# Bidirectional gated delta-rule and attention mixer with gated, layer-normalised output

A Trainium2 kernel in Tile, and a series of changes to it. Each change is traced through the code, then its result is given.

Weights stream in as chunks of up to 1,024 columns: `prep` loads one by DMA, splits it into a high part `wh` on ScalarE and a low part `wl` on VectorE, and `mm3` sums three matmuls into a PSUM tile. `mixer` runs the projections while the delta-rule and attention work waits as generators in `fg` and `bg`, which `slot` advances after each row tile of a chunk's matmuls. `tail` computes the output projection, a layer norm, a gated second product and a second layer norm over `y`, whose two row halves `t` and eight 512-column blocks `g` go to `self.out`. In the last norm `out` scales a block by `rs[t]` and adds `q`, a matmul of `lt[t]` with `rows[:, g]` that carries the mean and bias terms. Data dependencies are tracked per tile and turned into semaphores, `keep_in_program_order` fixes the order of the matmuls, and `issue_after` queues work behind a chosen instruction.

## The inputs

The reference program's inputs, by name, type and shape:

~~~text
x: float32 [1, 256, 4096]
p: float32 [1, 1, 256, 256]
w_in: float32 [1, 4096, 14400]
conv_w: float32 [1, 5, 4096]
a_log: float32 [1, 2, 16]
dt_bias: float32 [1, 2, 16]
gdn_norm_w: float32 [1, 128]
w_out: float32 [1, 4096, 4096]
ln1_g: float32 [1, 4096]
ln1_b: float32 [1, 4096]
w_ple_gate: float32 [1, 4096, 4096]
w_ple_up: float32 [1, 256, 4096]
ln2_g: float32 [1, 4096]
ln2_b: float32 [1, 4096]
~~~

## The kernel

This version passes the check below. Parts that the changes do not touch are left out, as marked.

~~~python
from contextlib import ExitStack
from functools import partial
import numpy as np
import concourse.bass as bass
import concourse.tile as tile
from concourse import mybir
F32 = mybir.dt.float32
F32R = mybir.dt.float32r
I32 = mybir.dt.int32
AF = mybir.ActivationFunctionType
ALU = mybir.AluOpType
AX = mybir.AxisListType
PSUM = bass.MemoryType.PSUM
P = 128
SEQ = 256
D = 4096
KT = D // P
NC = 512
KC = 2
NCH = KT // KC
NPAIR = 4
ALPHA = float(2.0 ** 0.25)
ISQ = float(128.0 ** -0.5)
L2_EPS = 1e-6
RMS_EPS = 1e-6
LN_EPS = 1e-5
PACE = 1.35
LAG = 2
def _const_layout():
    off, o = {}, 0
    for name, n in (
        ("ident", 128), ("m1", 256), ("m2", 256), ("lnc", 512), ("cos", 256), ("sin", 256),
        ("up32", 32), ("i32", 32), ("quad", 4), ("one", 2),
    ):
        off[name] = (o, n)
        o += n
    return off, o
COFF, CLEN = _const_layout()
def _constants():
    i = np.arange(P)
    c = {}
    c["ident"] = np.eye(P)
    c["m1"] = np.concatenate([i[:, None] > i[None, :], i[:, None] < i[None, :]], 1)
    c["m2"] = np.concatenate([i[:, None] <= i[None, :], i[:, None] >= i[None, :]], 1)
    s = np.arange(SEQ)
    dist = np.abs(s[:, None] - s[None, :])
    cnt = (dist <= 64) * 1 + (dist % 4 == 0) * 1 + (dist % 16 == 0) * 1
    lnc = np.where(cnt > 0, np.log(np.maximum(cnt, 1)), -1e30)
    c["lnc"] = lnc.reshape(2, P, SEQ).transpose(1, 0, 2).reshape(P, 2 * SEQ)
    half = 64
    inv = np.float32(1.0) / (np.float32(10000.0) ** (np.arange(half, dtype=np.float32) / np.float32(half)))
    ang = s.astype(np.float32)[:, None] * inv[None, :].astype(np.float32)
    cos, sin = np.cos(ang), np.sin(ang)
    c["cos"] = np.concatenate([cos, cos], 1).reshape(2, P, P).transpose(1, 0, 2).reshape(P, 2 * P)
    c["sin"] = np.concatenate([-sin, sin], 1).reshape(2, P, P).transpose(1, 0, 2).reshape(P, 2 * P)
    k = np.arange(32)
    c["up32"] = i[:, None] % 32 < k[None, :]
    c["i32"] = i[:, None] % 32 == k[None, :]
    c["quad"] = i[:, None] // 32 == np.arange(4)[None, :]
    c["one"] = np.ones((P, 2))
    return np.ascontiguousarray(np.concatenate([np.asarray(c[n], np.float32) for n in COFF], 1))
class Kernel:
    def __init__(self, tc, a, out):
        self.tc, self.nc, self.a, self.out = tc, tc.nc, a, out
        self.fg, self.bg = [], []
        self.dmas, self.whs, self.wls, self.drop = [], [], [], ()
        self.free, self.used, self.ready = [None] * 3, [], []
    def mmul(self, out, **kw):
        self.tc.keep_in_program_order(self.nc.tensor.matmul(out, **kw))
    def mm3(self, out, l, r, start=True, stop=True):
        self.mmul(out, lhsT=l[0], rhs=r[0], start=start, stop=False)
        self.mmul(out, lhsT=l[0], rhs=r[1], start=False, stop=False)
        self.mmul(out, lhsT=l[1], rhs=r[0], start=False, stop=stop)
    def trans(self, out, in_, ident):
        self.tc.keep_in_program_order(self.nc.tensor.transpose(out, in_, ident))
    def slot(self):
        for q in (self.fg, self.bg):
            if not q:
                continue
            q[0][1] -= 1
            while q and q[0][1] <= 0:
                try:
                    q[0][1] = next(q[0][0])
                except StopIteration:
                    q.pop(0)
            if self.fg:
                break
    def later(self, gen, q=None):
        (self.bg if q is None else q).append([gen, 1])
    def drain(self):
        while self.bg or self.fg:
            self.slot()
    def prep(self):
        self.free += self.used
        self.used.clear()
        if not self.wq:
            return
        place = self.free.pop(0)
        src, shape = self.wq.pop(0)
        nc = self.nc
        raw = self.wp.tile([P, KC * NC], F32, tag="raw", name="raw", bufs=3)
        if place is None:
            wh = self.wp.tile([P, KC * NC], F32R, tag="wh", name="wh", bufs=3)
            wl = self.wp.tile([P, KC * NC], F32R, tag="wl", name="wl", bufs=3)
        else:
            wh = self.xp.tile([P, KC * NC], F32R, tag=f"xh{place}", name="wh")
            wl = self.xp.tile([P, KC * NC], F32R, tag=f"xl{place}", name="wl")
        n = shape[0] * shape[1]
        raw, wh, wl = raw[:, :n], wh[:, :n], wl[:, :n]
        self.dmas.append(nc.sync.dma_start(raw, src).ins)
        self.whs.append(nc.scalar.copy(wh, raw).ins)
        self.wls.append(nc.vector.tensor_tensor(wl, raw, wh.bitcast(F32), op=ALU.subtract).ins)
        m = shape[1]
        self.ready.append((place, [w.rearrange("p (k n) -> p k n", n=m) for w in (wh, wl)]))
    def chunk(self):
        self.fill()
        return self.take()
    def paced(self):
        with ExitStack() as s:
            for q in (self.dmas, self.whs, self.wls):
                s.enter_context(self.tc.issue_after(q[-1]))
            return s.pop_all()
    def fill(self):
        while self.wq and self.free + self.used:
            self.prep()
    def take(self):
        place, w = self.ready.pop(0)
        if place not in self.drop:
            self.used.append(place)
        return w
    def mm(self, accs, w, lhs, kts, first, last, ts=(0, 1), n=slice(0, NC)):
        wh, wl = w
        for j, kt in enumerate(kts):
            for t in ts:
                self.mm3(accs[t][:, n], lhs(kt, t), (wh[:, j, n], wl[:, j, n]),
                         first and j == 0, last and j == len(kts) - 1)
            self.slot()
    def group(self, lhs, accs=None, chunks=range(NCH), first=True, last=True, hook=None):
        accs = accs or self.accs()
        chunks = list(chunks)
        for c in chunks:
            self.mm(accs, self.chunk(), lhs, [2 * c, 2 * c + 1],
                    first and c == chunks[0], last and c == chunks[-1])
            if hook:
                hook(c)
        return accs
    def accs(self):
        return [self.pa.tile([P, NC], F32, tag="acc", name="acc") for _ in range(2)]
    def ps(self, *dims):
        t = self.pm.tile([P, NC], F32, tag="mx", name="mx")
        if len(dims) == 2:
            return t.rearrange("p (a b) -> p a b", b=dims[1])[:, :dims[0]]
        if len(dims) == 3:
            return t.rearrange("p (a b c) -> p a b c", b=dims[1], c=dims[2])[:, :dims[0]]
        return t
    def split(self, h, l, src):
        self.nc.scalar.copy(h, src)
        self.nc.vector.tensor_tensor(l, src, h.bitcast(F32), op=ALU.subtract)
    def rsqrt(self, x, n, pool, name="rs"):
        nc = self.nc
        tile = lambda k, dt=F32: pool.tile([P, n], dt, tag=name + k, name=name + k, bufs=2)
        hi, y0, t, t2, y1, r = tile("i", I32), tile("y", I32), tile("t"), tile("u"), tile("f"), tile("r")
        V = nc.vector
# ... lines 164 to 174 left out
    def cst(self, name, *dims):
        o, n = COFF[name]
        t = self.consts[:, o:o + n]
        if len(dims) == 2:
            return t.rearrange("p (a b) -> p a b", b=dims[1])
        if len(dims) == 3:
            return t.rearrange("p (a b c) -> p a b c", b=dims[1], c=dims[2])
        return t
    def gates(self, ab):
        nc, cp, sp = self.nc, self.cp, self.mp
        tmp = sp.tile([P, 512], F32, tag="th", name="g_tmp", bufs=2)
# ... lines 186 to 190 left out
        self.g = cp.tile([P, 2, 2, 16], F32, name="g")
        self.beta = cp.tile([P, 2, 2, 16], F32, name="beta")
        g2 = self.g.rearrange("p t d h -> p t (d h)")
        b2 = self.beta.rearrange("p t d h -> p t (d h)")
        V = nc.vector
# ... lines 196 to 216 left out
        self.gh = cp.tile([P, 2, 2, 16], F32R, name="gh")
        self.gl = cp.tile([P, 2, 2, 16], F32R, name="gl")
        self.split(self.gh, self.gl, self.g)
        self.m1r = cp.tile([P, 2, P], F32R, name="m1r")
# ... lines 221 to 228 left out
        self.E = cp.tile([P, 4, 16], F32, name="E")
        self.nEd = cp.tile([P, 2, 16], F32, name="nEd")
# ... lines 231 to 233 left out
    def conv_silu(self, nat, base, i, dst):
# ... lines 235 to 240 left out
        cv = mp.tile([P, 2, SEQ], F32, tag="cv", name="cv", bufs=1)
# ... lines 242 to 251 left out
        th = mp.tile([P, 2, SEQ], F32, tag="th", name="th", bufs=2)
# ... lines 253 to 255 left out
    def gdn_kq(self, st, p, nat):
        nc, mp = self.nc, self.mp
        m2 = self.cst("m2", 2, P)
        st.kq = [mp.tile([P, 2, 2, SEQ], F32R, tag=f"kq{i}", name="kq", bufs=1) for i in range(2)]
        sq = mp.tile([P, 2, 2, P], F32, tag="Q", name="sq", bufs=2)
        S = mp.tile([P, 2, 2, 2], F32, tag="st_S", name="st_S", bufs=2)
# ... lines 262 to 264 left out
        for kh in range(2):
            kqT = mp.tile([P, 2, SEQ], F32, tag="S", name="kqT", bufs=2)
# ... lines 267 to 270 left out
        for kh in range(2):
            hl = [x[:, kh] for x in st.kq]
            kd = mp.tile([P, 2, P], F32, tag="kd", name="kd", bufs=2)
            ko = [
                mp.tile([P, 2, 2, P], F32R, tag="koh", name="koh", bufs=2),
                mp.tile([P, 2, 2, P], F32R, tag=f"o{kh}", name="kol", bufs=1)]
            kqm = mp.tile([P, 2, 2, P], F32, tag="kqm", name="kqm", bufs=2)
# ... lines 278 to 288 left out
            dg = mp.tile([P, 2, P], F32, tag="b32", name="dg", bufs=1)
# ... lines 290 to 295 left out
        S = S.rearrange("p a b c -> p (a b c)")
# ... lines 297 to 299 left out
        st.vsc = mp.tile([P, 2, 2, 2], F32, tag="st_v", name="st_v", bufs=2)
        nc.vector.scalar_tensor_tensor(st.vsc.rearrange("p a b c -> p (a b c)"), S, 0.5, rs, op0=ALU.mult, op1=ALU.mult)
        r2 = mp.tile([P, 2, 2, 2], F32, tag="st_r2", name="st_r2", bufs=2)
        nc.vector.tensor_tensor(r2.rearrange("p a b c -> p (a b c)"), rs, rs, op=ALU.mult)
        st.rq = mp.tile([P, 2, 2, 2], F32, tag="st_q", name="st_q", bufs=2)
        nc.vector.tensor_scalar(st.rq.rearrange("p a b c -> p (a b c)"), rs, ISQ, None, op0=ALU.mult)
        st.c = mp.tile([P, 2, 2, 4], F32, tag="st_c", name="st_c", bufs=2)
# ... lines 307 to 311 left out
        st.ce = mp.tile([P, 2, 4], F32, tag="st_ce", name="st_ce", bufs=2)
# ... lines 313 to 315 left out
    def gdn_v(self, st, p, nat):
        nc, mp = self.nc, self.mp
        ident = self.cst("ident")
        st.V = mp.tile([P, 2, 4, P], F32, tag="V", name="V", bufs=1)
        for kh in range(2):
            vT = mp.tile([P, 2, SEQ], F32, tag="S", name="vT", bufs=2)
# ... lines 322 to 329 left out
    def delta(self, st, p, os_):
        nc, mp = self.nc, self.mp
        m2 = self.cst("m2", 2, P)
        KH = range(2)
# ... lines 334 to 337 left out
        for kh in KH:
            for d in range(2):
                G = mp.tile([P, 2, 2, 2, P], F32R, tag=("X", "Y")[d], name="G", bufs=2)
# ... lines 341 to 347 left out
        F, B, Q = [], [], []
        for kh in KH:
            fb = mp.tile([P, 2, 4, P], F32, tag="fb", name="fb", bufs=2)
# ... lines 351 to 361 left out
        b32 = mp.tile([P, 2, 4, 32], F32, tag="b32", name="b32", bufs=1)
        bs = mp.tile([P, 2, 8, 32], F32, tag="bs", name="bs", bufs=1)
        z = mp.tile([P, 2, 8, 32], F32, tag="z", name="z", bufs=1)
        r = mp.tile([P, 2, 8, 32], F32, tag="r", name="r", bufs=1)
        cr = mp.tile([P, 2, 8, 32], F32, tag="cr", name="cr", bufs=1)
# ... lines 367 to 384 left out
        for kh in KH:
            Q.append(mp.tile([P, 2, 4, P], F32, tag="Q", name="Q", bufs=2))
# ... lines 387 to 405 left out
        X = [mp.tile([P, 4, 2, P], F32, tag="X", name="X", bufs=2) for kh in KH]
        Y = [mp.tile([P, 4, 2, P], F32, tag="Y", name="Y", bufs=2) for kh in KH]
# ... lines 408 to 420 left out
        def runs(x, i):
            v = x[:, i]
            return bass.AP(tensor=v.tensor, offset=v.offset, ap=[list(v.ap[0]), [64, 2], [160, 2], [1, 32]])
        halves = lambda x, i: x[:, i].rearrange("p d (a c) -> p (d a) c", a=2)[:, 0:4:3]
        sub = lambda x, n: x.rearrange("p (a b c) -> p a b c", b=2, c=32) if n == 32 else x.rearrange("p (a c) -> p a c", a=2)
        for n, pick in ((32, runs), (64, halves)):
            S = []
            for kh in KH:
# ... lines 429 to 431 left out
                S.append(mp.tile([P, 4, P], F32, tag="S", name="S", bufs=2))
# ... lines 433 to 454 left out
        DH = [(d, h) for d in range(2) for h in range(2)]
        wa, us = [], []
        for kh in KH:
# ... lines 458 to 460 left out
            wa.append(mp.tile([P, 2, 2, P], F32, tag="X", name="wa", bufs=2))
            us.append([mp.tile([P, 2, 2, P], F32R, tag=tag, name="us", bufs=2) for tag in ("fb", "kqm")])
# ... lines 463 to 472 left out
        for kh in KH:
# ... lines 474 to 477 left out
            vb.append(mp.tile([P, 2, 2, P], F32, tag="S", name="vb", bufs=2))
            o = mp.tile([P, 2, 2, P], F32, tag=f"o{kh}", name="o", bufs=1)
# ... lines 480 to 488 left out
        for kh in KH:
# ... lines 490 to 492 left out
            wb.append(mp.tile([P, 2, 2, P], F32, tag="kqm", name="wb", bufs=2))
# ... lines 494 to 505 left out
    def gdn_rest(self, st, p):
        nc, mp = self.nc, self.mp
        ident = self.cst("ident")
        ms = mp.tile([P, 2, 2, 2], F32, tag="ms", name="ms", bufs=2)
        os_ = []
        yield from self.delta(st, p, os_)
        for kh in range(2):
            sq = mp.tile([P, P], F32, tag="sqo", name="sqo", bufs=2)
# ... lines 514 to 517 left out
        t1 = mp.tile([P, 2, 2, 2], F32, tag="f_t", name="f_t", bufs=1)
        f = mp.tile([P, 2, 2, 2], F32, tag="f_f", name="f_f", bufs=1)
# ... lines 520 to 528 left out
        yt = mp.tile([P, 4, SEQ], F32, tag="V", name="yt", bufs=1)
# ... lines 530 to 547 left out
    def keep(self, i, yt):
        if i % 4 < 3:
            self.nc.sync.dma_start(self.yd[i], yt.rearrange("p a b -> p (a b)"))
        else:
            self.ylast[i] = yt
    def zgate(self, accs, zs):
        nc = self.nc
        for t in range(2):
            th = self.mp.tile([P, 2 * SEQ], F32, tag="th", name="thz", bufs=2)
            nc.scalar.activation(th, accs[t], AF.Tanh, scale=0.5)
            nc.vector.scalar_tensor_tensor(zs[:, t], th, 1.0, accs[t], op0=ALU.add, op1=ALU.mult)
            yield 1
    def rope(self, accs, dst):
        nc = self.nc
        cos, sin = self.cst("cos", 2, P), self.cst("sin", 2, 2, 64)
        for t in range(2):
            x = accs[t].rearrange("p (h d) -> p h d", d=P)
            d = dst[:, t].rearrange("p (h d) -> p h d", d=P)
            tmp = self.mp.tile([P, 4, P], F32, tag="th", name="rtmp", bufs=2)
# ... lines 567 to 573 left out
    def att_T(self, st, nat, name, scale):
        nc = self.nc
        ident = self.cst("ident")
        hl = [self.mp.tile([P, 4, SEQ], F32R, tag=tag, name=name + "T", bufs=2) for tag in ("fb", "Y")]
# ... lines 578 to 588 left out
    def att_scores(self, st):
# ... lines 590 to 592 left out
        st.vs = [mp.tile([P, 2, NC], F32R, tag=f"kq{i}", name="vs", bufs=1) for i in range(2)]
        self.split(*st.vs, st.v)
        st.pt = []
        st.den = mp.tile([P, 4, 2], F32, tag="den", name="den", bufs=2)
        def scores(h):
            ps = self.ps(2, SEQ)
            for t in range(2):
                self.mm3(ps[:, t], [x[:, h, t * P:(t + 1) * P] for x in st.q], [x[:, h] for x in st.k])
            sm = mp.tile([P, 2, SEQ], F32, tag="S", name="sm", bufs=2)
            nm = mp.tile([P, 2], F32, tag="nm", name="nm", bufs=2)
            nc.vector.tensor_tensor(sm, ps, lnc, op=ALU.add)
            nc.vector.tensor_reduce(nm, sm, axis=AX.X, op=ALU.max, negate=True)
            for t in range(2):
                nc.scalar.activation(sm[:, t], sm[:, t], AF.Exp, bias=nm[:, t:t + 1], accum_out=st.den[:, h, t:t + 1])
            return sm
        sms = []
        for h in range(5):
# ... lines 610 to 612 left out
            if h:
# ... lines 614 to 617 left out
                if h % 2:
                    pp = [mp.tile([P, 2, 2, SEQ], F32R, tag=tag, name="pT", bufs=2) for tag in "XQ"]
# ... lines 620 to 623 left out
    def att_av(self, st, b):
# ... lines 625 to 627 left out
        rd = mp.tile([P, 4, 2], F32, tag="rd", name="rd", bufs=2)
        nc.vector.reciprocal(rd, st.den)
        yt = mp.tile([P, 4, SEQ], F32, tag="nat", name="yt", bufs=2)
# ... lines 631 to 635 left out
        for hp in range(2):
# ... lines 637 to 641 left out
            gT = mp.tile([P, 2, SEQ], F32, tag="kqm", name="gT", bufs=2)
# ... lines 643 to 651 left out
    def build(self):
        nc, tc, a = self.nc, self.tc, self.a
        with ExitStack() as ctx:
            self.cp = ctx.enter_context(tc.tile_pool(name="cp", bufs=1))
            self.xp = ctx.enter_context(tc.tile_pool(name="xp", bufs=1))
            dp = ctx.enter_context(tc.tile_pool(name="dp", bufs=1, space=bass.MemoryType.DRAM))
            self.yd = {i: dp.tile([P, 4 * SEQ], F32, name=f"yd{i}") for i in (0, 1, 2, 4, 5, 6)}
            self.ylast = {}
            self.wp = ctx.enter_context(tc.tile_pool(name="wp", bufs=1))
            self.pa = ctx.enter_context(tc.tile_pool(name="pa", bufs=4, space=PSUM))
            self.pm = ctx.enter_context(tc.tile_pool(name="pm", bufs=4, space=PSUM))
            with tc.tile_pool(name="mp", bufs=1) as self.mp:
                self.mixer()
            with tc.tile_pool(name="lp", bufs=1) as self.lp:
                self.tail()
    def xtiles(self):
        h, l = {}, {}
        def new(i):
            h[i] = self.xp.tile([P, 4, SEQ], F32R, tag=f"xh{i}", name=f"xh{i}")
            l[i] = self.xp.tile([P, 4, SEQ], F32R, tag=f"xl{i}", name=f"xl{i}")
        lhs = lambda kt, t: (h[kt // 4][:, kt % 4, t * P:(t + 1) * P], l[kt // 4][:, kt % 4, t * P:(t + 1) * P])
        return h, l, lhs, new
    def mixer(self):
        nc, a = self.nc, self.a
        big = lambda name, g, cs=range(NCH): [(a[name][g, c], (KC, NC)) for c in cs]
        self.wq = [(a["w0"][kt], (1, NC + 64)) for kt in range(KT)]
        for g in range(27):
            self.wq += big("w1", g)
        parts = ([0, 1, 2, 3, 4, 5, 8, 9, 10, 11, 12, 13], [6, 7, 14, 15])
        for cs in parts:
            for g in range(2):
                self.wq += big("w2", g, cs)
        for g in range(2, 8):
            self.wq += big("w2", g)
        self.wq += [(a["wup"][g], (KC, NC)) for g in range(4)]
        for g in range(8):
            ws = big("w3", g)
            if 1 <= g < 5:
                ws.insert(3, (a["wup"][3 + g], (KC, NC)))
            self.wq += ws
        xh, xl, lhs, new = self.xtiles()
        accs = self.accs()
        self.consts = self.cp.tile([P, CLEN], F32, name="consts")
        self.convw = self.cp.tile([P, 32, 5], F32, name="convw")
        self.normw = self.cp.tile([P, 1], F32, name="normw")
        self.lnT = self.cp.tile([P, 2, KT], F32, name="lnT")
        def load_x(kt, n):
            raw = self.mp.tile([P, 2, SEQ], F32, tag="nat", name="xraw", bufs=2)[:, 0:n]
            nc.sync.dma_start(raw, a["xT"][kt:kt + n].rearrange("k p s -> p k s"))
            if kt % 4 == 0:
                new(kt // 4)
            r = slice(kt % 4, kt % 4 + n)
            self.split(xh[kt // 4][:, r], xl[kt // 4][:, r], raw)
        M = (NC + 64) // 2
        accs = [[self.pa.tile([P, NC], F32, tag="acc", name="acc")[:, 0:M] for _ in range(2)] for t in range(2)]
        def first(kt, w, ts=(0, 1)):
            wh, wl = [x.rearrange("p k (c n) -> p (k c) n", c=2) for x in w]
            for t in ts:
                for c in range(2):
                    self.mm3(accs[t][c], lhs(kt, t), (wh[:, c], wl[:, c]), kt == 0, kt == KT - 1)
            self.slot()
        for kt in range(KT):
            if kt < 2 or kt % 2 == 0:
                load_x(kt, 1 if kt < 2 else 2)
            self.prep()
            if 0 < kt < KT - 1:
                first(kt - 1, self.take())
            if kt == 16:
                nc.sync.dma_start(self.consts, a["consts"])
                nc.sync.dma_start(self.convw, a["convw"])
                nc.sync.dma_start(self.normw, a["normw"])
                nc.sync.dma_start(self.lnT, a["lnT"])
        self.fill()
        ws = [self.take(), self.take()]
        for t in range(2):
            for i in range(2):
                first(KT - 2 + i, ws[i], (t,))
        yh, yl, self.lhs_y, newy = self.xtiles()
        def ysplit(c):
            if c % 2 == 0 and c // 2 - 1 in (0, 1, 2, 4, 5, 6):
                i = c // 2 - 1
                raw = self.wp.tile([P, 4, SEQ], F32, tag="raw", name="yraw", bufs=3)
                nc.sync.dma_start(raw.rearrange("p a b -> p (a b)"), self.yd[i])
                newy(i)
                self.split(yh[i], yl[i], raw)
        class St:
            pass
        for b in range(4):
            st, sa = St(), St()
            for part in range(7):
                if b or part:
                    accs = self.group(lhs, hook=ysplit if (b, part) == (3, 6) else None)
                if part < 2:
                    nat = self.mp.tile([P, 2, NC], F32, tag="nat", name="nat", bufs=2)
                    if b == 0 and part == 0:
                        ab = self.mp.tile([P, 2, 64], F32, tag="sqo", name="ab", bufs=2)
                        for t in range(2):
                            nc.scalar.copy(nat[:, t, 0:M], accs[t][0])
                            nc.scalar.copy(nat[:, t, M:NC], accs[t][1][:, 0:NC - M])
                            nc.scalar.copy(ab[:, t], accs[t][1][:, NC - M:M])
                        self.later(self.gates(ab))
                    else:
                        for t in range(2):
                            nc.scalar.copy(nat[:, t], accs[t])
                    self.later((self.gdn_kq, self.gdn_v)[part](st, b, nat))
                    if part == 1:
                        self.later(self.gdn_rest(st, b))
                elif part < 4:
                    nat = self.mp.tile([P, 2, NC], F32, tag="nat", name="nat", bufs=2)
                    self.later(self.rope(accs, nat), self.fg)
                    self.later(self.att_T(sa, nat, "qk"[part - 2], ISQ if part == 2 else 1.0))
                elif part == 4:
                    sa.v = self.mp.tile([P, 2, NC], F32, tag="va", name="va", bufs=1)
# ... lines 765 to 767 left out
                else:
                    zs = self.mp.tile([P, 2, NC], F32, tag="zs", name="zs", bufs=1)
# ... lines 770 to 779 left out
    def tail(self):
        nc, a, lp = self.nc, self.a, self.lp
        ident = self.cst("ident")
        y = lp.tile([P, 2, 8, NC], F32, name="y")
        pT = lp.tile([P, 2, SEQ], F32, tag="xs", name="pT_", bufs=5)
        ph = lp.tile([P, 2, SEQ], F32R, name="ph")
        pl = lp.tile([P, 2, SEQ], F32R, name="pl")
        nc.sync.dma_start(pT, a["pT"])
        self.split(ph, pl, pT)
        st1, st2 = ([lp.tile([P, 8, 6], F32, name=f"st{i}_{t}") for t in range(2)] for i in range(2))
        lhs_p = lambda kt, t: (ph[:, kt, t * P:(t + 1) * P], pl[:, kt, t * P:(t + 1) * P])
        ple = []
        def embed():
            g = len(ple)
            accs = self.accs() if g < 2 else [self.ps(), self.ps()]
            self.mm(accs, self.chunk(), lhs_p, [0, 1], True, True)
            pe = lp.tile([P, 2, NC], F32, tag=f"ple{g % 4}", name="ple")
            nc.scalar.mul(pe[:, 0], accs[0], 0.5)
            nc.vector.tensor_scalar(pe[:, 1], accs[1], 0.5, None, op0=ALU.mult)
            ple.append(pe)
        rows = lp.tile([P, 8, NC], F32R, name="rows")
        nc.gpsimd.memset(rows.bitcast(F32), 0.0)
        sel = lp.tile([5, 2], F32, name="sel")
        nc.sync.dma_start(sel, a["sel"])
        n5 = lp.tile([P, 2, P], F32R, name="n5")
        nc.gpsimd.memset(n5.bitcast(F32), 0.0)
        for t in range(2):
            nc.scalar.copy(n5[:, t, 3:5], self.cst("one"))
        def mk_rows(g):
            r5 = lp.tile([5, NC], F32, tag="xs", name="r5", bufs=5)
            nc.sync.dma_start(r5, a["rows"][:, g * NC:(g + 1) * NC])
            rh = lp.tile([5, NC], F32R, tag="rh", name="rh", bufs=1)
            rl = lp.tile([5, NC], F32, tag="rl", name="rl", bufs=1)
            nc.scalar.copy(rh, r5)
            nc.vector.tensor_tensor(rl, r5, rh.bitcast(F32), op=ALU.subtract)
            nc.scalar.mul(r5, rh.bitcast(F32), sel[:, 1:2])
            nc.vector.scalar_tensor_tensor(rows[0:5, g], rl, sel[:, 0:1], r5, op0=ALU.mult, op1=ALU.add)
        todo = []
        def hook(c):
            if todo:
                with self.paced():
                    todo.pop(0)()
        rest = range(NCH - 3, NCH)
        for g in range(8):
            xs = []
            for t in range(2):
                x = lp.tile([P, NC], F32, tag="xs", name="xs", bufs=5)
                nc.sync.dma_start(x, a["x"][t * P:(t + 1) * P, g * NC:(g + 1) * NC])
                xs.append(x)
            def fin(t, g=g, xs=xs, accs=None):
                nc.vector.scalar_tensor_tensor(y[:, t, g], xs[t], ALPHA, accs[t], op0=ALU.mult, op1=ALU.add)
                nc.vector.bn_stats(st1[t][:, g], y[:, t, g])
            if g < 7:
                if g < 2:
                    accs = self.group(self.lhs_y, self.oacc[g], [6, 7, 14, 15], False, True, hook=hook)
                else:
                    accs = self.group(self.lhs_y, hook=hook)
                todo += [partial(fin, t, accs=accs) for t in range(2)]
                continue
            def more(c):
                hook(c)
                if c in (5, 7, 9, 11):
                    self.free.append(c // 2)
# ... lines 843 to 853 left out
        def norm(g, ts=(0, 1)):
            for t in ts:
                rstd, nmr = norms[t]
                nc.scalar.activation(y[:, t, g], y[:, t, g], AF.Identity, scale=rstd, bias=nmr)
        def norm_T(g):
            newh(g)
            for k2 in range(2):
                ps = self.ps(2, SEQ)
                for c in range(2):
                    for t in range(2):
                        j = 2 * k2 + c
                        self.trans(ps[:, c, t * P:(t + 1) * P], y[:, t, g, j * P:(j + 1) * P], ident)
                ht = lp.tile([P, 2, SEQ], F32, tag="th2", name="ht", bufs=4)
                for c in range(2):
                    j = 2 * k2 + c
                    kt = 4 * g + j
                    gs, bs = self.lnT[:, 0, kt:kt + 1], self.lnT[:, 1, kt:kt + 1]
                    nc.vector.tensor_scalar(ht[:, c], ps[:, c], gs, bs, op0=ALU.mult, op1=ALU.add)
                r = slice(2 * k2, 2 * k2 + 2)
                self.split(hh[g][:, r], hl[g][:, r], ht)
        with self.tc.issue_after(self.last):
            norm(0)
            embed()
# ... lines 877 to 879 left out
        norm_T(0)
        embed()
        R = 7
        for g in range(8):
            gb = []
            def factors(g=g, gb=gb):
                for i in range(3):
                    r = lp.tile([P, NC], F32, tag="xs", name=f"gb{i}", bufs=5)
                    nc.sync.dma_start(r, a["lnr"][i:i + 1, g * NC:(g + 1) * NC].to_broadcast([P, NC]))
                    gb.append(r)
            def resid(t, g=g, gb=gb):
                nc.vector.tensor_tensor(y[:, t, g], y[:, t, g], gb[0], op=ALU.mult)
                nc.vector.tensor_tensor(y[:, t, g], y[:, t, g], gb[1], op=ALU.add)
            late = {6: factors, 7: partial(resid, 0), 8: partial(resid, 1)}
            def fin(t, n=slice(0, NC), st=None, g=g, accs=None):
                th = lp.tile([P, NC], F32, tag="th2", name="th2", bufs=4)[:, n]
                yy = y[:, t, g, n]
                nc.scalar.activation(th, accs[t][:, n], AF.Tanh, scale=0.5)
                nc.vector.scalar_tensor_tensor(th, th, 1.0, ple[g][:, t, n], op0=ALU.add, op1=ALU.mult)
                nc.vector.scalar_tensor_tensor(yy, yy, ALPHA, th, op0=ALU.mult, op1=ALU.add)
                nc.vector.bn_stats(st2[t][:, g] if st is None else st, yy)
            def zmul(t, g=g, gb=gb, e=nc.vector):
                e.tensor_tensor(y[:, t, g], y[:, t, g], gb[2], op=ALU.mult)
            accs = self.accs()
            if g < 7:
                for c in range(NCH):
                    if g == 0 and c % 2 == 0 and 1 + c // 2 < 8:
                        norm_T(1 + c // 2)
                        if 2 + c // 2 < 8:
                            with self.paced():
                                norm(2 + c // 2)
                    self.mm(accs, self.chunk(), lhs, [2 * c, 2 * c + 1], c == 0, c == NCH - 1)
                    if c in late:
                        with self.paced():
                            late[c]()
                    else:
                        hook(c)
                todo += [partial(fin, t, accs=accs) for t in range(2)]
                if g < 4:
                    todo.append(embed)
                todo += [partial(mk_rows, g), partial(zmul, 0), partial(zmul, 1)]
        halves = [slice(i * SEQ, (i + 1) * SEQ) for i in range(2)]
        acc1 = [accs[1], self.accs()[0]]
        todo.append(partial(mk_rows, 7))
        for c in range(NCH - R):
            w = self.chunk()
            self.mm(accs, w, lhs, [2 * c, 2 * c + 1], c == 0, False, ts=(0,))
            for i in range(2):
                self.mm([None, acc1[i]], w, lhs, [2 * c, 2 * c + 1], c == 0, False, ts=(1,), n=halves[i])
            if c in late:
                with self.paced():
                    late[c]()
            else:
                hook(c)
            if c % 2 and c // 2 < R - 3:
                self.free.append(c // 2)
        self.fill()
        rest = range(NCH - R, NCH)
        ws = [self.take() for _ in rest]
        for w, c in zip(ws, rest):
            self.mm(accs, w, lhs, [2 * c, 2 * c + 1], False, c == NCH - 1, ts=(0,))
        fin(0, accs=accs)
        st7 = lp.tile([P, 9, 6], F32, name="st7")
        nc.vector.tensor_copy(st7[:, 0:7], st2[1][:, 0:7])
        lt = [None, None]
        def rows_T(t):
            ps = self.ps()[:, 0:P]
            self.trans(ps, n5[:, t].bitcast(F32), ident)
            lt[t] = lp.tile([P, P], F32R, name=f"lt{t}")
            nc.scalar.copy(lt[t], ps)
        def shift(t, g, q=None):
            q = self.ps() if q is None else q
            self.mmul(q, lhsT=lt[t], rhs=rows[:, g], start=True, stop=True)
            return q
        def store(t, g):
            nc.sync.dma_start(self.out[t * P:(t + 1) * P, g * NC:(g + 1) * NC], y[:, t, g])
        def out(t, g, q=None):
            if q is None:
                q = shift(t, g)
            nc.vector.scalar_tensor_tensor(y[:, t, g], y[:, t, g], rs[t], q, op0=ALU.mult, op1=ALU.add)
            store(t, g)
        def out_pe(t, g, q):
            self.mmul(q, lhsT=dg, rhs=y[:, t, g], start=True, stop=False)
            self.mmul(q, lhsT=lt[t], rhs=rows[:, g], start=False, stop=True)
            nc.scalar.copy(y[:, t, g], q)
            store(t, g)
        rs = [self.ln_stats(st2[0], "l20", n5[:, 0])[0], None]
        zmul(0, e=nc.gpsimd)
        for i in range(2):
            n = halves[i]
            accs[1] = acc1[i]
            for w, c in zip(ws, rest):
                if i and c == NCH - 5:
                    rows_T(0)
                if i and c >= NCH - 4:
                    out(0, 2 * (c - NCH + 4))
                    out(0, 2 * (c - NCH + 4) + 1)
                self.mm(accs, w, lhs, [2 * c, 2 * c + 1], False, c == NCH - 1, ts=(1,), n=n)
            fin(1, n, st7[:, 7 + i], accs=accs)
        rs[1] = self.ln_stats(st7, "l21", n5[:, 1])[0]
        zmul(1, e=nc.gpsimd)
        dg = lp.tile([P, P], F32, name="dg")
        nc.scalar.mul(dg, ident, rs[1])
        rows_T(1)
        banks = [self.accs()[0] for _ in range(2)]
        qs = [shift(1, g) for g in range(2)]
        for g in range(2):
            out(1, g, qs[g])
        for i in range(2):
            out_pe(1, 7 - i, banks[i])
            for g in range(2 + 2 * i, 4 + 2 * i):
                out(1, g)
    def ln_stats(self, st, name, n5=None):
        nc, lp = self.nc, self.lp
        V = nc.vector
        mv = lp.tile([P, 2], F32, name=name + "m")
        V.bn_aggr(mv, st)
        x = lp.tile([P, 1], F32, name=name + "v")
        V.tensor_scalar(x, mv[:, 1:2], LN_EPS, None, op0=ALU.add)
        rs = self.rsqrt(x, 1, lp, name)
        nmr = lp.tile([P, 1], F32, name=name + "n")
        self.last = V.scalar_tensor_tensor(nmr, mv[:, 0:1], -1.0, rs, op0=ALU.mult, op1=ALU.mult).ins
        if n5 is not None:
            m2, r2 = mv[:, 0:1].to_broadcast([P, 2]), rs.to_broadcast([P, 2])
            V.scalar_tensor_tensor(n5[:, 0:3:2], m2, -1.0, r2, op0=ALU.mult, op1=ALU.mult)
            self.last = V.tensor_tensor(n5[:, 1:2], nmr, n5[:, 0:1].bitcast(F32), op=ALU.subtract).ins
        return rs, nmr
def _tiles(w):
    n = w.shape[1]
    k = w.shape[0] // (KC * P)
    return w.reshape(k, KC, P, n).transpose(0, 2, 1, 3).reshape(k, P, KC * n)
def _arrays(inp):
    f = lambda n: np.asarray(inp[n])
# ... lines 1013 to 1015 left out
    Z = slice
# ... lines 1017 to 1053 left out
def kernel(**inputs):
# ... lines 1055 to 1058 left out
    aps = {
        n: nc.dram_tensor("in_" + n, v.shape, mybir.dt.from_np(v.dtype), kind="ExternalInput").ap()
        for n, v in arrays.items()
    }
    out = nc.dram_tensor("out_y", (SEQ, D), F32, kind="ExternalOutput").ap()
# ... lines 1064 to 1068 left out
~~~

## The check

Each version is built for the chip and then run in the instruction-level simulator with its race detector on. The run must end, and the outputs must be finite and agree with the reference within bounds. A version can fail by a data race (a PSUM bank conflict among them), a semaphore race, a deadlock, NaN or inf, wrong values, a read of memory that it has not written, or a refusal by the build. The simulator fills memory that was never written with NaN and refuses most reads of bytes that still belong to an earlier tile. Tile gives a tile its slot at its first write; tiles of one tag take their slots in the order in which the code first writes them, while other ready work may be reordered; a deadlock over slots is found when the kernel is built.

## Change 1, to the kernel above

~~~diff
--- before.py
+++ after.py
@@ -978,16 +978,12 @@
             fin(1, n, st7[:, 7 + i], accs=accs)
         rs[1] = self.ln_stats(st7, "l21", n5[:, 1])[0]
         zmul(1, e=nc.gpsimd)
-        dg = lp.tile([P, P], F32, name="dg")
-        nc.scalar.mul(dg, ident, rs[1])
-        rows_T(1)
-        banks = [self.accs()[0] for _ in range(2)]
-        qs = [shift(1, g) for g in range(2)]
-        for g in range(2):
-            out(1, g, qs[g])
-        for i in range(2):
-            out_pe(1, 7 - i, banks[i])
-            for g in range(2 + 2 * i, 4 + 2 * i):
+        with self.tc.issue_after(self.last):
+            qs = [shift(0, g) for g in (6, 7)]
+            rows_T(1)
+            for g, q in zip((6, 7), qs):
+                out(0, g, q)
+            for g in range(8):
                 out(1, g)
     def ln_stats(self, st, name, n5=None):
         nc, lp = self.nc, self.lp
~~~

The change replaces the closing `dg`/`out_pe` sequence with a block under `issue_after(self.last)` that calls `shift` and `out` for row half 0, blocks 6 and 7, then `out(1, g)` for all eight blocks. Two things are to be checked: whether the four `mx` slots suffice while `qs` is held across `rows_T(1)`, and whether `out(0, g)` updates each `y[:, 0, g]` exactly once.

`pm` is opened with `bufs=4`, and each `self.ps()` asks for one tile of tag `mx`. In the new block `shift(0, 6)` and `shift(0, 7)` take two slots. The transpose in `rows_T(1)` takes a third and gives it back after `nc.scalar.copy(lt[t], ps)`, and `shift(1, 0)` takes the fourth. The two held tiles are released by the Vector instructions of `out(0, g, q)`, which wait for no later tile, so four slots suffice.

`NCH` is 16. The loop over `rest`, which the diff leaves alone, calls `out(0, 2 * (c - NCH + 4))` and `out(0, 2 * (c - NCH + 4) + 1)` for `c` from 12 to 15 when `i` is 1. Those are blocks 0 to 7, so blocks 6 and 7 of row half 0 already hold `y` times `rs[0]` plus `q`, and are stored.

The new block runs `out(0, g, q)` on these two again. Dependency tracking orders the second update after the first and does not drop it: the value becomes (y·rs + q)·rs + q. The second store puts it over rows 0 to 127, columns 3072 to 4095, which end up normalised twice.

Verdict: it gives wrong values.

Result: the version gave wrong values.

~~~text
output 0 (1, 256, 4096): relative error 6.988e-02 (under 2e-2 is asked for); farthest at (0, 61, 3696): -3.9519639015197754 for -4.855142116546631
~~~

## Change 2, to the kernel above

~~~diff
--- before.py
+++ after.py
@@ -957,37 +957,28 @@
             if q is None:
                 q = shift(t, g)
             nc.vector.scalar_tensor_tensor(y[:, t, g], y[:, t, g], rs[t], q, op0=ALU.mult, op1=ALU.add)
-            store(t, g)
-        def out_pe(t, g, q):
-            self.mmul(q, lhsT=dg, rhs=y[:, t, g], start=True, stop=False)
-            self.mmul(q, lhsT=lt[t], rhs=rows[:, g], start=False, stop=True)
-            nc.scalar.copy(y[:, t, g], q)
-            store(t, g)
+            nc.sync.dma_start(self.out[t * P:(t + 1) * P, g * NC:(g + 1) * NC], y[:, t, g])
         rs = [self.ln_stats(st2[0], "l20", n5[:, 0])[0], None]
         zmul(0, e=nc.gpsimd)
         for i in range(2):
             n = halves[i]
             accs[1] = acc1[i]
             for w, c in zip(ws, rest):
-                if i and c == NCH - 5:
+                if i and c == NCH - 4:
                     rows_T(0)
-                if i and c >= NCH - 4:
-                    out(0, 2 * (c - NCH + 4))
-                    out(0, 2 * (c - NCH + 4) + 1)
+                if i and c >= NCH - 3:
+                    out(0, 2 * (c - NCH + 3))
+                    out(0, 2 * (c - NCH + 3) + 1)
                 self.mm(accs, w, lhs, [2 * c, 2 * c + 1], False, c == NCH - 1, ts=(1,), n=n)
             fin(1, n, st7[:, 7 + i], accs=accs)
         rs[1] = self.ln_stats(st7, "l21", n5[:, 1])[0]
         zmul(1, e=nc.gpsimd)
-        dg = lp.tile([P, P], F32, name="dg")
-        nc.scalar.mul(dg, ident, rs[1])
-        rows_T(1)
-        banks = [self.accs()[0] for _ in range(2)]
-        qs = [shift(1, g) for g in range(2)]
-        for g in range(2):
-            out(1, g, qs[g])
-        for i in range(2):
-            out_pe(1, 7 - i, banks[i])
-            for g in range(2 + 2 * i, 4 + 2 * i):
+        with self.tc.issue_after(self.last):
+            qs = [shift(0, g) for g in (6, 7)]
+            rows_T(1)
+            for g, q in zip((6, 7), qs):
+                out(0, g, q)
+            for g in range(8):
                 out(1, g)
     def ln_stats(self, st, name, n5=None):
         nc, lp = self.nc, self.lp
~~~

The change starts `rows_T(0)` and the `out(0, g)` calls one chunk later, moves blocks 6 and 7 of row half 0 into a closing block under `issue_after(self.last)`, and removes `out_pe` and `dg`. Two things are to be checked: whether every `(t, g)` block is updated and stored exactly once, and whether the closing block's `mx` tiles get slots in an order that can complete.

`NCH` is 16 and `rest` covers `c` from 9 to 15. With `i` equal to 1, `rows_T(0)` is traced at `c` = 12, and `c` = 13, 14 and 15 call `out(0, 0)` to `out(0, 5)`. The closing block adds `out(0, 6, q)`, `out(0, 7, q)` and `out(1, g)` for eight values of `g`. That makes 6 + 2 + 8 = 16 calls on 16 different blocks, and each call holds one update and one `nc.sync.dma_start`. Every block is updated and stored once.

Tag `mx` has four slots. The closing matmuls write in program order: `shift(0, 6)`, `shift(0, 7)`, the transpose of `rows_T(1)`, then `shift(1, 0)`, which is the fourth tile. `shift(1, 1)` needs a slot given back by an earlier reader, either the ScalarE copy into `lt[1]` or the Vector update of block 6.

The Vector updates are queued behind `self.last`, the final instruction of `ln_stats(st7, "l21", n5[:, 1])`. That instruction depends on `fin(1, ...)` and its `acc` matmuls, all traced earlier, and on no `mx` tile of the block. Each slot is therefore freed by work that waits only on earlier work.

Verdict: it passes the check.

Result: the version passed the check.

## Change 3, on top of change 2

~~~diff
--- before.py
+++ after.py
@@ -797,12 +797,10 @@
             nc.scalar.mul(pe[:, 0], accs[0], 0.5)
             nc.vector.tensor_scalar(pe[:, 1], accs[1], 0.5, None, op0=ALU.mult)
             ple.append(pe)
-        rows = lp.tile([P, 8, NC], F32R, name="rows")
-        nc.gpsimd.memset(rows.bitcast(F32), 0.0)
+        rows = lp.tile([5, 8, NC], F32R, name="rows")
         sel = lp.tile([5, 2], F32, name="sel")
         nc.sync.dma_start(sel, a["sel"])
-        n5 = lp.tile([P, 2, P], F32R, name="n5")
-        nc.gpsimd.memset(n5.bitcast(F32), 0.0)
+        n5 = lp.tile([P, 2, 5], F32R, name="n5")
         for t in range(2):
             nc.scalar.copy(n5[:, t, 3:5], self.cst("one"))
         def mk_rows(g):
@@ -813,7 +811,7 @@
             nc.scalar.copy(rh, r5)
             nc.vector.tensor_tensor(rl, r5, rh.bitcast(F32), op=ALU.subtract)
             nc.scalar.mul(r5, rh.bitcast(F32), sel[:, 1:2])
-            nc.vector.scalar_tensor_tensor(rows[0:5, g], rl, sel[:, 0:1], r5, op0=ALU.mult, op1=ALU.add)
+            nc.vector.scalar_tensor_tensor(rows[:, g], rl, sel[:, 0:1], r5, op0=ALU.mult, op1=ALU.add)
         todo = []
         def hook(c):
             if todo:
@@ -943,16 +941,14 @@
         nc.vector.tensor_copy(st7[:, 0:7], st2[1][:, 0:7])
         lt = [None, None]
         def rows_T(t):
-            ps = self.ps()[:, 0:P]
+            ps = self.ps()[0:5, 0:P]
             self.trans(ps, n5[:, t].bitcast(F32), ident)
-            lt[t] = lp.tile([P, P], F32R, name=f"lt{t}")
+            lt[t] = lp.tile([5, P], F32R, name=f"lt{t}")
             nc.scalar.copy(lt[t], ps)
-        def shift(t, g, q=None):
-            q = self.ps() if q is None else q
+        def shift(t, g):
+            q = self.ps()
             self.mmul(q, lhsT=lt[t], rhs=rows[:, g], start=True, stop=True)
             return q
-        def store(t, g):
-            nc.sync.dma_start(self.out[t * P:(t + 1) * P, g * NC:(g + 1) * NC], y[:, t, g])
         def out(t, g, q=None):
             if q is None:
                 q = shift(t, g)
~~~

The change shrinks `rows`, `n5` and `lt[t]` from 128 rows or columns to the five in use, drops the zero memsets of `rows` and `n5`, and removes `store` and the `q` argument of `shift`. Two things are to be checked: whether all five columns of `n5` and all eight blocks of `rows` are written before they are read, and whether the transpose and matmul operands agree on five partitions.

`nc.scalar.copy(n5[:, t, 3:5], self.cst("one"))` writes columns 3 and 4. In `ln_stats`, `n5[:, 0:3:2]` covers columns 0 and 2 and `n5[:, 1:2]` covers column 1, and each call precedes its `rows_T(t)`. All five columns are written. For `rows`, `mk_rows` is queued for `g` from 0 to 6 and once for 7. Each loop with `g < 7` has 13 calls of `hook` against at most six queued items, so five items remain after `g` = 6. With `mk_rows(7)` there are six, and `c` = 0 to 5 of the last loop pop exactly six. Every block is written in full before a `shift`, so no memset is needed.

The Trainium skill, page "TensorE: Matmul & The Clock Gate", gives a matmul as `lhsT.T @ rhs` and a transpose as `in.T @ identity`. `n5[:, t]` is 128 by 5, so its transpose is 5 by 128, the shape of `self.ps()[0:5, 0:P]` and `lt[t]`. `shift` then contracts five partitions of `lt[t]` with five of `rows[:, g]`. In `mk_rows`, `rl`, `sel`, `r5` and `rows[:, g]` also have five partitions each.

Verdict: it passes the check.

Result: the version passed the check.

## Change 4, on top of change 3

~~~diff
--- before.py
+++ after.py
@@ -695,8 +695,12 @@
         self.convw = self.cp.tile([P, 32, 5], F32, name="convw")
         self.normw = self.cp.tile([P, 1], F32, name="normw")
         self.lnT = self.cp.tile([P, 2, KT], F32, name="lnT")
+        self.raws = [("X", "Y", "Q", "fb")[kt % 4] for kt in range(KT)]
+        xtags = [("nat", 2), ("kq0", 1), ("nat", 2), ("kq1", 1)]
         def load_x(kt, n):
-            raw = self.mp.tile([P, 2, SEQ], F32, tag="nat", name="xraw", bufs=2)[:, 0:n]
+            tag, bufs = xtags[0]
+            xtags.append(xtags.pop(0))
+            raw = self.mp.tile([P, 2, SEQ], F32, tag=tag, name="xraw", bufs=bufs)[:, 0:n]
             nc.sync.dma_start(raw, a["xT"][kt:kt + n].rearrange("k p s -> p k s"))
             if kt % 4 == 0:
                 new(kt // 4)
~~~

The change rotates the `xraw` staging tiles of `load_x` over the tags `nat`, `kq0` and `kq1`, and sets a list `self.raws` of tag names. Two things are to be checked: whether the single-slot `kq0` and `kq1` tiles are released before their next first write, including that of `st.kq`, and whether `prep` stays correct with `self.raws` set.

`load_x` runs at `kt` = 0, at 1 and at every even `kt` from 2 to 30, 17 calls in all. The rotation gives `kq0` to `kt` = 1, 8, 16 and 24, and `kq1` to 4, 12, 20 and 28. Each tile is first written by its DMA and read only by the two instructions of `split`. Those write slices of `xh` and `xl` tiles made by `new(kt // 4)`, whose slots have no earlier holder, since `free` starts as `[None] * 3` and `prep` has used no `xp` place. The two readers depend on the DMA and on no matmul, and a weight copy ahead of them in an engine's order needs its own DMA and matmuls of earlier chunks, so the single slot always comes back.

`st.kq` is made in `gdn_kq`, which `later` queues after this loop and `slot` advances no earlier than the group of part 1. It thus stands behind all four staging tiles of its tag. At 1,024 fp32 elements per partition it is also larger than the 512 of `xraw`, so the slot size does not grow.

`prep` in the version it starts from asks for `self.wp.tile([P, KC * NC], F32, tag="raw", name="raw", bufs=3)` whatever `self.raws` holds. The list of 32 strings requests no tile, and the weight path keeps its three slots.

Verdict: it passes the check.

Result: the version passed the check.

## Change 5, to the kernel above

~~~diff
--- before.py
+++ after.py
@@ -29,8 +29,8 @@
 def _const_layout():
     off, o = {}, 0
     for name, n in (
-        ("ident", 128), ("m1", 256), ("m2", 256), ("lnc", 512), ("cos", 256), ("sin", 256),
-        ("up32", 32), ("i32", 32), ("quad", 4), ("one", 2),
+        ("ident", 128), ("m1", 256), ("m2", 256), ("up32", 32), ("i32", 32), ("quad", 4), ("one", 2),
+        ("lnc", 512), ("cos", 256), ("sin", 256),
     ):
         off[name] = (o, n)
         o += n
@@ -65,6 +65,7 @@
         self.fg, self.bg = [], []
         self.dmas, self.whs, self.wls, self.drop = [], [], [], ()
         self.free, self.used, self.ready = [None] * 3, [], []
+        self.raws = []
     def mmul(self, out, **kw):
         self.tc.keep_in_program_order(self.nc.tensor.matmul(out, **kw))
     def mm3(self, out, l, r, start=True, stop=True):
@@ -90,7 +91,7 @@
     def drain(self):
         while self.bg or self.fg:
             self.slot()
-    def prep(self):
+    def prep(self, first=False):
         self.free += self.used
         self.used.clear()
         if not self.wq:
@@ -98,7 +99,10 @@
         place = self.free.pop(0)
         src, shape = self.wq.pop(0)
         nc = self.nc
-        raw = self.wp.tile([P, KC * NC], F32, tag="raw", name="raw", bufs=3)
+        if self.raws:
+            raw = self.mp.tile([P, KC * NC], F32, tag=self.raws.pop(0), name="raw", bufs=2)
+        else:
+            raw = self.wp.tile([P, KC * NC], F32, tag="raw", name="raw", bufs=3)
         if place is None:
             wh = self.wp.tile([P, KC * NC], F32R, tag="wh", name="wh", bufs=3)
             wl = self.wp.tile([P, KC * NC], F32R, tag="wl", name="wl", bufs=3)
@@ -107,9 +111,13 @@
             wl = self.xp.tile([P, KC * NC], F32R, tag=f"xl{place}", name="wl")
         n = shape[0] * shape[1]
         raw, wh, wl = raw[:, :n], wh[:, :n], wl[:, :n]
-        self.dmas.append(nc.sync.dma_start(raw, src).ins)
-        self.whs.append(nc.scalar.copy(wh, raw).ins)
-        self.wls.append(nc.vector.tensor_tensor(wl, raw, wh.bitcast(F32), op=ALU.subtract).ins)
+        parts = [slice(0, n // 2), slice(n // 2, n)] if first else [slice(0, n)]
+        for i, r in enumerate(parts):
+            q = nc.scalar if first and i == 0 else nc.sync
+            self.dmas.append(q.dma_start(raw[:, r], src[:, r]).ins)
+        for r in parts:
+            self.whs.append(nc.scalar.copy(wh[:, r], raw[:, r]).ins)
+            self.wls.append(nc.vector.tensor_tensor(wl[:, r], raw[:, r], wh[:, r].bitcast(F32), op=ALU.subtract).ins)
         m = shape[1]
         self.ready.append((place, [w.rearrange("p (k n) -> p k n", n=m) for w in (wh, wl)]))
     def chunk(self):
@@ -695,13 +703,27 @@
         self.convw = self.cp.tile([P, 32, 5], F32, name="convw")
         self.normw = self.cp.tile([P, 1], F32, name="normw")
         self.lnT = self.cp.tile([P, 2, KT], F32, name="lnT")
+        self.raws = [("X", "Y", "Q", "fb")[kt % 4] for kt in range(KT)]
+        xtags = [("nat", 2), ("kq0", 1), ("nat", 2), ("kq1", 1)]
         def load_x(kt, n):
-            raw = self.mp.tile([P, 2, SEQ], F32, tag="nat", name="xraw", bufs=2)[:, 0:n]
+            tag, bufs = xtags[0]
+            xtags.append(xtags.pop(0))
+            raw = self.mp.tile([P, 2, SEQ], F32, tag=tag, name="xraw", bufs=bufs)[:, 0:n]
             nc.sync.dma_start(raw, a["xT"][kt:kt + n].rearrange("k p s -> p k s"))
             if kt % 4 == 0:
                 new(kt // 4)
             r = slice(kt % 4, kt % 4 + n)
-            self.split(xh[kt // 4][:, r], xl[kt // 4][:, r], raw)
+            h, l = xh[kt // 4][:, r], xl[kt // 4][:, r]
+            if kt:
+                self.split(h, l, raw)
+            else:
+                nc.vector.tensor_copy(h, raw)
+                nc.vector.tensor_tensor(l, raw, h.bitcast(F32), op=ALU.subtract)
+        zero = self.mp.tile([P, P], F32, tag="sqo", name="zero", bufs=2)
+        nc.vector.memset(zero, 0.0)
+        warm = self.ps()
+        for _ in range(6):
+            self.mmul(warm[:, 0:P], lhsT=zero, rhs=zero, start=True, stop=True)
         M = (NC + 64) // 2
         accs = [[self.pa.tile([P, NC], F32, tag="acc", name="acc")[:, 0:M] for _ in range(2)] for t in range(2)]
         def first(kt, w, ts=(0, 1)):
@@ -713,14 +735,13 @@
         for kt in range(KT):
             if kt < 2 or kt % 2 == 0:
                 load_x(kt, 1 if kt < 2 else 2)
-            self.prep()
+            self.prep(kt == 0)
             if 0 < kt < KT - 1:
                 first(kt - 1, self.take())
-            if kt == 16:
-                nc.sync.dma_start(self.consts, a["consts"])
-                nc.sync.dma_start(self.convw, a["convw"])
-                nc.sync.dma_start(self.normw, a["normw"])
-                nc.sync.dma_start(self.lnT, a["lnT"])
+        n = COFF["lnc"][0]
+        with self.tc.issue_after(self.dmas[-1]):
+            nc.sync.dma_start(self.consts[:, 0:n], a["consts"][:, 0:n])
+            nc.sync.dma_start(self.convw, a["convw"])
         self.fill()
         ws = [self.take(), self.take()]
         for t in range(2):
@@ -739,6 +760,11 @@
         for b in range(4):
             st, sa = St(), St()
             for part in range(7):
+                if (b, part) == (0, 1):
+                    with self.tc.issue_after(self.dmas[-1]):
+                        nc.sync.dma_start(self.consts[:, n:], a["consts"][:, n:])
+                        nc.sync.dma_start(self.normw, a["normw"])
+                        nc.sync.dma_start(self.lnT, a["lnT"])
                 if b or part:
                     accs = self.group(lhs, hook=ysplit if (b, part) == (3, 6) else None)
                 if part < 2:
@@ -920,7 +946,6 @@
                 todo += [partial(mk_rows, g), partial(zmul, 0), partial(zmul, 1)]
         halves = [slice(i * SEQ, (i + 1) * SEQ) for i in range(2)]
         acc1 = [accs[1], self.accs()[0]]
-        todo.append(partial(mk_rows, 7))
         for c in range(NCH - R):
             w = self.chunk()
             self.mm(accs, w, lhs, [2 * c, 2 * c + 1], c == 0, False, ts=(0,))
@@ -976,6 +1001,9 @@
                     out(0, 2 * (c - NCH + 4) + 1)
                 self.mm(accs, w, lhs, [2 * c, 2 * c + 1], False, c == NCH - 1, ts=(1,), n=n)
             fin(1, n, st7[:, 7 + i], accs=accs)
+        idle = self.accs()[0]
+        for _ in range(19):
+            self.mmul(idle, lhsT=lt[0], rhs=rows[:, 0], start=True, stop=True)
         rs[1] = self.ln_stats(st7, "l21", n5[:, 1])[0]
         zmul(1, e=nc.gpsimd)
         dg = lp.tile([P, P], F32, name="dg")
~~~

The change reorders and splits the `consts` load, stages early inputs through `mp` tags, halves the first weight load, adds `warm` and `idle` matmuls, and removes the queued `mk_rows` call for block 7. Two things are to be checked: whether each part of `consts` is loaded before its first reader, and whether `rows[0:5, 7]` holds its block's values when `shift` reads it.

The new layout puts `ident`, `m1`, `m2`, `up32`, `i32`, `quad` and `one` first, so `n` is 710, and `lnc`, `cos` and `sin` follow. Columns up to `n` are loaded after the first loop, and the rest at `(b, part) == (0, 1)`, just before `self.group`. `gates` and `gdn_kq` are only queued at part 0. `slot` advances them from `mm`, in that group at the earliest, so both loads are traced ahead of them. This place holds.

`rows` is cleared once by `nc.gpsimd.memset(rows.bitcast(F32), 0.0)`, and `mk_rows(g)` then fills `rows[0:5, g]`. The loop queues `partial(mk_rows, g)` only under `if g < 7`, which gives blocks 0 to 6. The diff deletes `todo.append(partial(mk_rows, 7))`, the call for block 7, whose rows stay zero.

`shift(0, 7)`, reached from `out` at `c` = 15, multiplies `lt[0]` with those zeros and yields `q` = 0. `out_pe(1, 7 - i, banks[i])` with `i` = 0 adds the same zeros for row half 1. Columns 3584 to 4095 of all 256 rows get only `y` times `rs[t]`. The mean and bias terms are missing there.

Verdict: it gives wrong values.

Result: the version gave wrong values.

~~~text
output 0 (1, 256, 4096): relative error 2.222e-02 (under 2e-2 is asked for); farthest at (0, 243, 3807): 0.7411504983901978 for 0.5164875984191895
~~~

## Change 6, to the kernel above

~~~diff
--- before.py
+++ after.py
@@ -969,11 +969,11 @@
             n = halves[i]
             accs[1] = acc1[i]
             for w, c in zip(ws, rest):
-                if i and c == NCH - 5:
+                if i and c == NCH - 4:
                     rows_T(0)
-                if i and c >= NCH - 4:
-                    out(0, 2 * (c - NCH + 4))
-                    out(0, 2 * (c - NCH + 4) + 1)
+                if i and c >= NCH - 3:
+                    out(0, 2 * (c - NCH + 3))
+                    out(0, 2 * (c - NCH + 3) + 1)
                 self.mm(accs, w, lhs, [2 * c, 2 * c + 1], False, c == NCH - 1, ts=(1,), n=n)
             fin(1, n, st7[:, 7 + i], accs=accs)
         rs[1] = self.ln_stats(st7, "l21", n5[:, 1])[0]
~~~

The change starts `rows_T(0)` and the paired `out(0, g)` calls one chunk later in the last loop over `rest`, shifting the block index to match, and leaves the closing sequence as it was. Two things are to be checked: whether `lt[0]` is written before the first `shift(0, g)` reads it, and whether all eight blocks of row half 0 reach `self.out`.

`ln_stats(st2[0], "l20", n5[:, 0])` is traced before the last loop over `rest`. With `i` equal to 1, `rows_T(0)` is now traced at `c` = `NCH - 4` = 12, and its `nc.scalar.copy(lt[t], ps)` writes `lt[0]`. The first `out(0, g)` comes at `c` = 13, and its `shift` reads `lt[t]`. That is a tracked read after a write, so the first place holds.

`NCH` is 16, so the condition `c >= NCH - 3` holds for `c` = 13, 14 and 15 only. The index `2 * (c - NCH + 3)` gives 0, 2 and 4, and with the `+ 1` calls the loop covers blocks 0 to 5. The closing sequence passes 1 as the first argument everywhere: `out(1, g, qs[g])` for blocks 0 and 1, `out_pe(1, 7 - i, banks[i])` for 7 and 6, and `out(1, g)` for 2 to 5.

Blocks 6 and 7 of row half 0 are therefore neither normalised nor stored. Rows 0 to 127, columns 3072 to 4095, of `self.out` are never written, and the simulator fills such memory with NaN. On a chip, too, the kernel would put no result there.

Verdict: it produces NaN or inf.

Result: the version produced NaN or inf.

~~~text
output 0 (1, 256, 4096): relative error nan (under 2e-2 is asked for); farthest at (0, 0, 3072): nan for 0.29992955923080444; 131072 of 1048576 elements are not finite
~~~
